# A change to a kernel

A Trainium2 kernel in raw Bass. Each change is traced through the code before it is run; then its result is given, and at the end why.

## The inputs

From the reference program:

~~~python
D_MODEL = 2048
BATCH = 1
SEQ = 256
DEPTH = 1
GRID_W = 64
CTX_LEN = 256
HA = 8
DK_A = 128
DV_A = 128
WK_A = HA * DK_A
WA = HA * DV_A
CHUNK_A = 64
POOL_WINDOWS = (2, 4, 8, 16)
N_POOL = 4
POOL_GW = 256
WB = N_POOL * POOL_GW
HQ = 8
HKV = 2
GQ = HQ // HKV
HD = 128
WC = HQ * HD
WINDOW = 128
BLOCK_Q = 128
ROPE_THETA = 10000.0
N_BRANCH = 3
BRANCH_W = 1024
D_FF = 4 * D_MODEL
N_ADA = 6
LN_EPS = 1e-5
RMS_EPS = 1e-6
ALPHA = (2.0 * DEPTH) ** 0.25
BETA = (8.0 * DEPTH) ** -0.25
COL_AQ = 0
COL_AI = COL_AQ + WK_A
COL_AG = COL_AI + WA
COL_AFF = COL_AG + WA
COL_AFB = COL_AFF + WK_A
COL_B = COL_AFB + WK_A
COL_CQ = COL_B + WB
COL_CK = COL_CQ + WC
COL_CV = COL_CK + HKV * HD
COL_GATE = COL_CV + HKV * HD
N_COLS = COL_GATE + N_BRANCH * D_MODEL
kernel_name = 'hybrid_dit_hgrn2_pool_swa_trunk'
_drawn_inputs = setup_inputs
def setup_inputs(seed: int = 0) -> dict:
    key = jax.random.key(seed)
    ks = jax.random.split(key, 20)
    def nrm(k, shape, s):
        return jax.random.normal(k, shape, jnp.float32) * s
    return {
        'x': nrm(ks[0], (BATCH, SEQ, D_MODEL), 1.0),
        'c': nrm(ks[1], (BATCH, D_MODEL), 1.0),
        'ctx': nrm(ks[2], (BATCH, CTX_LEN, D_MODEL), 1.0),
        'c_ctx': nrm(ks[3], (D_MODEL,), 1.0),
        'w_ada': nrm(ks[4], (DEPTH, D_MODEL, N_ADA * D_MODEL), 0.3 * D_MODEL ** -0.5),
        'b_ada': nrm(ks[5], (DEPTH, N_ADA * D_MODEL), 0.02),
        'w_in': nrm(ks[6], (DEPTH, D_MODEL, N_COLS), D_MODEL ** -0.5),
        'hgrn_lb': nrm(ks[7], (DEPTH, 2, WK_A), 0.1),
        'hgrn_norm': 1.0 + nrm(ks[8], (DEPTH, WA), 0.1),
        'pool_w': nrm(ks[9], (DEPTH, N_POOL, POOL_GW, POOL_GW), POOL_GW ** -0.5),
        'pool_scale': 1.0 + nrm(ks[10], (DEPTH, WB), 0.1),
        'attn_sink': nrm(ks[11], (DEPTH, HQ), 0.5),
        'w_branch': nrm(ks[12], (DEPTH, N_BRANCH, BRANCH_W, D_MODEL), BRANCH_W ** -0.5),
        'w_out': nrm(ks[13], (DEPTH, D_MODEL, D_MODEL), BETA * D_MODEL ** -0.5),
        'ln1_g': 1.0 + nrm(ks[14], (DEPTH, D_MODEL), 0.1),
        'ln1_b': nrm(ks[15], (DEPTH, D_MODEL), 0.02),
        'w_ff1': nrm(ks[16], (DEPTH, D_MODEL, D_FF), D_MODEL ** -0.5),
        'w_ff2': nrm(ks[17], (DEPTH, D_FF, D_MODEL), BETA * D_FF ** -0.5),
        'ln2_g': 1.0 + nrm(ks[18], (DEPTH, D_MODEL), 0.1),
        'ln2_b': nrm(ks[19], (DEPTH, D_MODEL), 0.02),
    }
def setup_inputs(seed=0):
    import zlib
    import numpy as np
    out = dict(_drawn_inputs(seed))
    spreads = {}
    factors = {'ctx': 8.0,
     'c_ctx': 8.0,
     'b_ada': 3.76,
     'hgrn_norm': 23.758,
     'pool_scale': 8.0,
     'attn_sink': 8.0,
     'ln1_b': 2.745,
     'ln2_b': 2.931}
    for name, (base, spread) in spreads.items():
        noise = np.random.default_rng([zlib.crc32(name.encode()), seed]).standard_normal(out[name].shape)
        drawn = base * np.exp(spread * noise) if base else spread * noise
        out[name] = jnp.asarray(drawn.astype(out[name].dtype))
    for name, factor in factors.items():
        out[name] = (out[name] * factor).astype(out[name].dtype)
    return out
~~~

## The kernel

This version passes the check below. Parts that the changes do not touch are left out, as marked.

~~~python
from contextlib import ExitStack
import numpy as np
import concourse.bass as bass
from concourse import mybir
F32 = mybir.dt.float32
F32R = mybir.dt.float32r
U8 = mybir.dt.uint8
ALU = mybir.AluOpType
ACT = mybir.ActivationFunctionType
AX = mybir.AxisListType.X
P = 128
D = 2048
T = 256
C = 256
KT = D // P
PW = 512
CK = 4
HEADS = 8
# ... lines 19 to 39 left out
class Stream:
# ... lines 41 to 43 left out
        self.split_order, self.halves = [], {}
        self.ring = RAW + EXTRA
        self.slots, self.uses, self.holder = [], [], []
    def add(self, kind, name, n, src, index, halves=2):
        self.place[name, n] = at = len(self.order)
        slot = at % self.ring
        before = [m for m in range(at) if self.slots[m] == slot]
        self.slots.append(slot)
        self.uses.append(len(before) + 1)
        self.holder.append(before[-1] if before else None)
        self.nth[name, n] = self.count[kind]
        self.count[kind] += 1
        self.order.append((kind, name, n, src, index))
        if kind == "s":
            self.split_order.append((name, n))
            first = sum(count for _, count in self.halves.values())
            self.halves[name, n] = (first, halves)
# ... lines 61 to 68 left out
    def split(self, name, n):
        return sum(self.halves[name, n])
# ... lines 71 to 85 left out
    for kt in range(KT):
# ... lines 87 to 90 left out
        if kt in (1, 5, 9, 14):
# ... lines 92 to 113 left out
        for pp in range(4):
# ... lines 115 to 130 left out
ST = stream()
class Panels:
# ... lines 133 to 136 left out
        self.last, self.base, self.before, self.own = {}, {}, {}, {}
    def together(self, banks, order, who):
        for at, (name, n, h) in enumerate(order):
# ... lines 140 to 146 left out
        for name, own in banks.items():
# ... lines 148 to 152 left out
    def add(self, name, first, chunks, banks, who):
        for n in range(first, first + chunks):
            for h in range(2):
                if n == first + chunks - 1 and h == 1:
                    self.base[name, first] = self.blocks
                    self.blocks += len(banks)
                    self.last[ST.half(name, n, h)] = ("blk_done", self.blocks)
                else:
                    self.used += 1
                    self.last[ST.half(name, n, h)] = ("w_used", self.used)
        self.before[name, first] = [self.bank.get(b) for b in banks]
        self.own[name, first] = self.emptied[who]
        for b in banks:
            self.emptied[who] += 1
            self.bank[b] = (who, self.emptied[who])
SIDE = ("side 0", "side 1", "side 2", "side 3")
def panels():
    pn = Panels()
    four = (0, 1, 2, 3)
# ... lines 172 to 177 left out
    pn.together({"vals": four, "keys": ("side 2", "side 3")}, order, "A")
    pn.add("vals", 4, 4, four, "A")
    pn.add("cv", 0, 2, (2, 3), "A")
    for it in range(4):
        pn.add("forget", 4 * it, 4, four, "A")
# ... lines 183 to 190 stand in the diff
            pn.add("gates", 24 * j + 6 * pp + 4, 2, (2, 3), "V")
    for i in range(4):
        pn.add("out", 4 * i, 4, (0, 1) if i % 2 == 0 else (2, 3), "V")
    for f in range(4):
        for i in range(4):
            pn.add("mlp", 32 * f + 4 * i, 4, (four, SIDE)[i % 2], "V")
        for i in range(4):
            pn.add("mlp", 32 * f + 16 + 4 * i, 4, (0, 1) if i % 2 == 0 else (2, 3), "V")
    return pn
PN = panels()
def build(nc, vecs, cst, rcnt, masks, xT, xtok, rows, w_ad1, w_ada, w_in, w_ck, w_cv, pool_w, w_br, w_out, w_f1, w_f2, outT):
    weights_of = {"w_ad1": w_ad1, "w_ada": w_ada, "w_in": w_in, "w_ck": w_ck, "w_cv": w_cv, "w_br": w_br, "w_out": w_out,
                  "w_f1": w_f1, "w_f2": w_f2}
    with ExitStack() as ctx:
        KB = 1024
# ... lines 206 to 208 left out
        def at(name, shape, off, dt=F32):
            return nc.alloc_sbuf_tensor_at(name, shape, dt, offset=base + int(off))
        slots = [at(f"raw{n}", [P, CK, PW], off * KB)
                 for n, off in enumerate((0, 8, 16, 24, 160, 168, 184, 208))]
        whi = at("whi", [P, 4, 2, PW], 32 * KB, F32R)
        wlo = at("wlo", [P, 4, 2, PW], 48 * KB, F32R)
        whi_end = at("whi_end", [P, 4, 2, PW], 128 * KB, F32R)
        wlo_end = at("wlo_end", [P, 4, 2, PW], 144 * KB, F32R)
        HALVES = ST.split(*ST.split_order[-1])
# ... lines 218 to 243 left out
        ya = ctx_half("ya", 8, HEADS)
        cq = ctx_half("cq", 24, HEADS)
        xb = ctx_half("xb", 16, HEADS)
# ... lines 247 to 288 left out
        ks = at("ks", [P, 2, T], 160 * KB)
        pin = at("pin", [P, 2, 272], 168 * KB)
        win = [at("win0", [P, 2, 272], 168 * KB + 2304), at("win1", [P, 2, 272], 168 * KB + 4608)]
        pd = at("pd", [P, HEADS, T], 176 * KB)
# ... lines 293 to 298 stand in the diff
        asum_hi = at("asum_hi", [P, PW], 216 * KB + 4 * K_COS, F32R)
        onesR = at("onesR", [P, P], 216 * KB + 4480, F32R)
        sg = at("sg", [P, 2, PW], 212 * KB)
        sq = at("sq", [P, 4, T], 212 * KB)
# ... lines 303 to 317 left out
        main = ctx.enter_context(nc.psum_tensor("main", [P, 4, 512], F32))
        side = ctx.enter_context(nc.psum_tensor("side", [P, 4, 512], F32))
        ADA_PS = 448
        def sem(name):
            return ctx.enter_context(nc.semaphore(name))
# ... lines 323 to 325 left out
        ended = {"w_used": sem("w_used"), "blk_done": sem("blk_done")}
        w_used, blk_done = ended["w_used"], ended["blk_done"]
        freed = {"A": sem("freed_by_act"), "V": sem("freed_by_dve")}
        (vec_in, mods_in, cst_in, mask_in, pool_ld, ax_ld, g1_ld, ln_ld, g2_ld, stored, silu_sig, silu_in, silu_hi, am_out, am_used,
# ... lines 330 to 342 stand in the diff
        def level_blocks(t, h):
            return t.rearrange("p e (n a h) -> p (e n) a h", a=2, h=h)
        def keys_of(unit):
            return slice(384, 512) if unit % 2 == 0 else slice(256, 384)
        def heads_of(it, b):
            first = (it % 2) * PW + HD * b
            return slice(first, first + HD)
        def cols(n):
            return slice(PW * n, PW * (n + 1))
# ... lines 352 to 359 left out
        def _(sp):
            for n, (kind, name, k, src, index) in enumerate(ST.order):
# ... lines 362 to 365 left out
                if ST.holder[n] is not None:
# ... lines 367 to 369 left out
                    elif was == "s":
                        sp.wait_ge(lo_made, ST.split(old, o))
# ... lines 372 to 384 left out
            for q in (1, 3):
                sp.wait_ge(y_out, q + 1)
                sp.dma_start(outT[0, :, cols(q)], res[:, 0, cols(q)]).then_inc(stored, 16)
            for n, q in enumerate((3, 2)):
                sp.wait_ge(row_out, n + 1)
                sp.dma_start(outT[1, :, cols(q)], res[:, 1, cols(q)]).then_inc(stored, 16)
            sp.wait_ge(y_out, 5)
            sp.dma_start(outT[1, :, cols(0)], res[:, 1, cols(0)]).then_inc(stored, 16)
        @block.scalar
        def _(act):
            A = nc.scalar.activation
            drain = nc.scalar.drain
            def split(name, n, halves=None):
                slot = ST.slot(name, n)
                act.wait_ge(raw_full[slot], ST.full(name, n))
                for h in halves or ST.halves_of(name, n):
                    q = ST.half(name, n, h)
                    if half_before(q):
                        which, count = half_before(q)
                        act.wait_ge(ended[which], count)
                    nc.scalar.copy(half_at(q)[0], slots[slot][:, 2 * h:2 * h + 2]).then_inc(hi_made, 1)
# ... lines 406 to 408 left out
            def blk(name, first, b):
                act.wait_ge(blk_done, PN.base[name, first] + b + 1)
# ... lines 411 to 413 left out
            A(sm[:].rearrange("p v k -> p (v k)"), vv[:, V_C:V_C + 2 * KT], ACT.Sigmoid).then_inc(silu_sig, 1)
            act.wait_ge(silu_in, 1)
            act.wait_ge(cleared, 1)
            nc.scalar.copy(sR[:, :, 0:2], sm[:].rearrange("p v k -> p k v")).then_inc(silu_hi, 1)
            def sums_out(n):
# ... lines 419 to 421 left out
                nc.scalar.copy(am[:, n % 2, 0:256], side[:, 1, 256 * (n % 2):256 * (n % 2) + 256]).then_inc(am_out, 1)
# ... lines 423 to 429 left out
            for kt in range(KT):
                sums_out(kt)
                modulated(kt)
                if kt == 0:
                    act.wait_ge(vals_in, 16)
                    nc.scalar.copy(whi[:, 0], slots[ST.slot("vals", 0)][:, 0:2]).then_inc(hi_made, 1)
# ... lines 436 to 444 left out
            def values_out(t):
                for b in range(4):
                    blk("vals", 4 * t, b)
                    nc.scalar.copy((vc, vl)[b // 2][:, b % 2, PW * t:PW * (t + 1)],
                                   main[:, b]).then_inc(freed["A"], 1)
            split("vals", 4)
            values_out(0)
            for b in range(2):
                blk("keys", 0, b)
                nc.scalar.copy(ak[:, b], side[:, 2 + b]).then_inc(freed["A"], 1)
# ... lines 455 to 459 left out
            for b in range(2):
                blk("cv", 0, b)
                nc.scalar.copy(av[:, 2 * b:2 * b + 2].rearrange("p a n -> p (a n)"),
                               main[:, 2 + b]).then_inc(freed["A"], 1)
            def key_copy(it):
                act.wait_ge(key_tr, it + 1)
                nc.scalar.copy(kcT[:], side[:, 0:2].rearrange("p a b -> p (a b)")).then_inc(key_cp, 1)
            def state_copy(it):
                act.wait_ge(st_ps, it + 1)
                nc.scalar.copy(st[:, 4 * it:4 * it + 4].rearrange("p a b -> p (a b)"), side[:, 2]).then_inc(st_cp, 1)
            def gate_log(it, b):
# ... lines 471 to 476 left out
                A(L[:], L[:], ACT.Ln, bias=1.0).then_inc(z_log, 1)
            def gate_keys(it, b):
                act.wait_ge(z_arg, it * 4 + b + 1)
                A(kctx[:, b], zLs[b % 2][:, 0:C], ACT.Exp).then_inc(key_in, 1)
            act.wait_ge(cleared, 2)
            nc.scalar.preload_act_table_set("natural_log_exp_and_others")
            for it in range(4):
# ... lines 484 to 493 left out
                for b in range(4):
# ... lines 495 to 499 left out
                    nc.scalar.copy(z4[:, b], main[:, b]).then_inc(freed["A"], 1)
            for k in range(8):
# ... lines 502 to 510 left out
                if k == 3:
                    for b in range(4):
                        blk("query", 0, b)
                        nc.scalar.copy(q_t[:, b], main[:, b, 0:T]).then_inc(freed["A"], 1)
# ... lines 515 to 518 left out
            def inverse_rms(i):
                nc.scalar.preload_act_table_set("natural_log_exp_and_others")
                act.wait_ge(o_ms, i + 1)
                A(o_r[i], side[:, 0:2].rearrange("p a (c b) -> p (a c) b", b=T), ACT.Ln, scale=4.0 / HD,
                  bias=4.0 * RMS_EPS)
                drain()
                A(o_r[i], o_r[i], ACT.Exp, scale=-0.5).then_inc(o_rs, 1)
                nc.scalar.preload_act_table_set("exp_and_others")
            def level_scores(i, k):
                act.wait_ge(lv_sc, i * 9 + k + 1)
                if i:
                    act.wait_ge(o_ps, i)
                for tile in range(2):
                    half = 1 - tile if LEVELS[k] == 128 else tile
# ... lines 533 to 541 stand in the diff
                nc.scalar.copy(ks[64:128, 0], ak[0:64, h, C:]).then_inc(at_sw, 1)
            nc.scalar.preload_act_table_set("exp_and_others")
            for i in range(2):
                for k in range(12):
# ... lines 546 to 565 stand in the diff
                        A(lv[1][:, 1], lf[:, 4 * i + 8:4 * i + 12], ACT.Exp).then_inc(o_exp, 1)
# ... lines 567 to 572 stand in the diff
                nc.scalar.copy(yR[j % 2][:, :, 0], (ya, xb, cq)[j]).then_inc(y_hi, 1)
            def sum_high(n):
                act.wait_ge(at_rot, 2)
                act.wait_ge(ada_used, n * 4 + 4)
                if n > 8:
                    act.wait_ge(asum_ps, n)
                nc.scalar.copy(asum_hi[:], asum[:]).then_inc(sum_hi, 1)
            def scores_high(h):
                act.wait_ge(at_rot, h + 1)
                nc.scalar.copy(q_hi[:], qr[:])
                nc.scalar.copy(k_hi[:], ak[:, h]).then_inc(qk_hi, 1)
            def gate_out(j, pp):
                first = 24 * j + 6 * pp
                for t in range(2):
                    blk("gates", first, t)
                    A(sg[:, t], main[:, t], ACT.Tanh, scale=0.5).then_inc(freed["A"], 1)
            def attended(h, e):
                act.wait_ge(at_o, h * 4 + e + 1)
                nc.scalar.copy(cq[:, h * 4 + e], side[:, 3, 0:T]).then_inc(at_y, 1)
            def attend(h, k):
                u, odd = divmod(k - ATTEND[h] - 2, 2)
                if not odd and 0 <= u < 8:
                    act.wait_ge(at_max, h * 8 + u + 1)
                    c = col[:, u % 2]
                    A(pr[:, u % 2], side[:, u % 2], ACT.Exp, bias=c[:, 2:3], scale=SCALE, accum_out=c[:, 3:4])
                    sink = h * 4 + (V_SINK + u // 2)
                    A(c[:, 4:5], vv[:, sink:sink + 1], ACT.Exp, bias=c[:, 2:3]).then_inc(at_exp, 1)
                u, odd = divmod(k - ATTEND[h] - 4, 2)
                if not odd and 0 <= u < 8:
                    act.wait_ge(at_tr, h * 8 + u + 1)
                    nc.scalar.copy(prT[:, (u // 2) % 2, :, (u % 2) * P:(u % 2 + 1) * P],
# ... lines 604 to 607 left out
            def pools_out():
                for b in range(8):
                    act.wait_ge(pool_ps, b // 2 * 2 + 2 if b < 6 else b + 1)
                    A(xb[:, b], side[:, (b % 7) // 2, (b % 7) % 2 * T:(b % 7) % 2 * T + T], ACT.Identity,
                      scale=vv[:, V_PSC + b:V_PSC + b + 1]).then_inc(pool_y, 1)
# ... lines 613 to 641 left out
            def merged_hi(pp):
                act.wait_ge(m_tr, pp + 1)
                src = side[:, 2 * (pp % 2):2 * (pp % 2) + 2].rearrange("p a (c b) -> p (a c) b", b=T)
                nc.scalar.mul(mR[:, 4 * pp:4 * pp + 4, 0], src, 0.5).then_inc(m_hi, 1)
            for pp in range(4):
                for k in range(6):
# ... lines 648 to 654 left out
                    if pp < 2 and k == 4:
                        act.wait_ge(ax_ld, 16)
                        nc.scalar.mul(ax[:, pp], ax[:, pp], ALPHA).then_inc(ax_in, 1)
            nc.scalar.preload_act_table_set("natural_log_exp_and_others")
            for n in range(15):
                split_after("out", n)
                if n == 0:
                    act.wait_ge(blk_done, PN.base["gates", 70] + 2)
# ... lines 663 to 665 left out
            def inverse_std(n, t):
                act.wait_ge(var_in, 2 * n + t + 1)
                A(rs[:, t:t + 1], mv[:, t, 1:2], ACT.Ln, bias=LN_EPS)
                drain()
                A(rs[:, t:t + 1], rs[:, t:t + 1], ACT.Exp, scale=-0.5).then_inc(rs_out, 1)
            inverse_std(0, 0)
            act.wait_ge(nm_out, 1)
# ... lines 673 to 676 left out
            def h2_high(q, own, nth):
                act.wait_ge(h2_tr, nth + 1)
                if q >= 2:
                    act.wait_ge(h2_lo, 2 * q + 2)
# ... lines 681 to 686 left out
                affine(h2[:, 4 * q + 1, 0], 1).then_inc(h2_hi, 1)
# ... lines 688 to 690 left out
                affine(h4[:, q % 2, 3], 3).then_inc(h2_hi, 1)
            def hidden_in(f, i):
                if f or i:
                    act.wait_ge(hid_lo, 4 * f + i)
                for b in range(4):
                    blk("mlp", 32 * f + 4 * i, b)
                    nc.scalar.copy(sq[:, b], (main, side)[i % 2][:, b, 0:T]).then_inc(hid_in, 1)
            def hidden_high(f, i):
                act.wait_ge(hid_pos, 4 * f + i + 1)
                A(hid[:, 4 * i:4 * i + 4, 0], sq[:], ACT.Square).then_inc(hid_hi, 1)
# ... lines 701 to 712 left out
            for f in range(4):
                for n in range(32):
# ... lines 715 to 722 left out
                    if f == 1 and n == 1:
                        act.wait_ge(x1_done, 1)
# ... lines 725 to 727 left out
            act.wait_ge(y_out, 1)
            act.dma_start(outT[0, :, cols(0)], res[:, 0, cols(0)]).then_inc(stored, 16)
            act.wait_ge(y_out, 3)
            act.dma_start(outT[0, :, cols(2)], res[:, 0, cols(2)]).then_inc(stored, 16)
            inverse_std(1, 1)
            for n, q in enumerate((3, 2, 1)):
                act.wait_ge(scaled, n + 1)
                nc.scalar.copy(res[:, 1, cols(q)], side[:, q]).then_inc(row_out, 1)
            act.wait_ge(row_out, 3)
# ... lines 737 to 739 left out
        def _(pool):
            nc.gpsimd.memset(sR[:].rearrange("p k n -> p (k n)"), 0.0).then_inc(cleared, 1)
            pool.wait_ge(mask_in, 16)
            nc.gpsimd.tensor_copy(mk[:], mk_in[:]).then_inc(cleared, 1)
            TT = nc.gpsimd.tensor_tensor
# ... lines 745 to 780 left out
            def rotate(h):
# ... lines 782 to 788 left out
                TT(qr[:], cq[:, 4 * h:4 * h + 4], cos4, ALU.mult)
# ... lines 790 to 795 left out
            def scores_low(h):
                pool.wait_ge(qk_hi, h + 1)
                TT(q_lo[:], qr[:], q_hi[:].bitcast(F32), ALU.subtract)
                TT(k_lo[:, h], ak[:, h], k_hi[:].bitcast(F32), ALU.subtract).then_inc(qk_lo, 1)
            def group_values(h):
                nc.gpsimd.tensor_copy(avg[:], av[:, :, HD * h:HD * (h + 1)]).then_inc(at_v, 1)
            rotate(0)
            scores_low(0)
            pool.wait_ge(o_ps, 2)
            group_values(0)
            def merge(j, pp):
                for t in range(2):
                    drain()
                    pool.wait_ge(freed["V"], PN.own["gates", 24 * j + 6 * pp + 4] + t + 1)
                    rows_m = m_t[:, t, cols(pp)].rearrange("p (a b) -> p a b", b=C)
# ... lines 811 to 813 left out
            for n in range(4):
                x2 = xb[:, 2 * n:2 * n + 2]
                drain()
                nc.gpsimd.tensor_copy(pin[:, :, 8:8 + T], x2)
                src, lo, hi = pin, 0, 272
                for step in range(n + 1):
# ... lines 820 to 822 left out
                    lo, hi = lo + left, hi - right
                    drain()
                    TT(win[step % 2][:, :, lo:hi], src[:, :, lo - left:hi - left], src[:, :, lo + right:hi + right],
# ... lines 826 to 842 left out
            for n in range(16):
                pool.wait_ge(hid_hi, n + 1)
# ... lines 845 to 847 left out
                TT(hid[:, own, 1], sq[:], hid[:, own, 0].bitcast(F32), ALU.subtract).then_inc(hid_lo, 1)
        @block.vector
        def _(dve):
            TT, TS, STT = nc.vector.tensor_tensor, nc.vector.tensor_scalar, nc.vector.scalar_tensor_tensor
            drain = nc.vector.drain
            def split(name, n, halves=None):
                slot = ST.slot(name, n)
                for h in halves or ST.halves_of(name, n):
                    q = ST.half(name, n, h)
                    dve.wait_ge(hi_made, q + 1)
                    TT(half_at(q)[1], slots[slot][:, 2 * h:2 * h + 2], half_at(q)[0].bitcast(F32),
                       ALU.subtract).then_inc(lo_made, 1)
# ... lines 860 to 862 left out
            def blk(name, first, b):
                dve.wait_ge(blk_done, PN.base[name, first] + b + 1)
# ... lines 865 to 877 left out
            def sum_low(n):
                dve.wait_ge(sum_hi, n - 7)
                TT(asum_lo[:], asum[:], asum_hi[:].bitcast(F32), ALU.subtract).then_inc(sum_lo, 1)
# ... lines 881 to 965 left out
            for b in range(4):
                blk("query", 4, b)
                nc.vector.tensor_copy(q_t[:, 4 + b], main[:, b, 0:T]).then_inc(freed["V"], 1)
# ... lines 969 to 975 left out
            def level_scores(i, k):
# ... lines 977 to 980 left out
                    dve.wait_ge(lv_cp, i * 9 + 2)
                for tile in range(2):
                    src = side[:, 2 * (k % 2) + tile].rearrange("p (e t) -> p e t", e=4)
# ... lines 984 to 989 stand in the diff
                drain()
                for e in range(4):
                    last = STT(ya[:, i * 4 + e], o_r[i][:, e], vv[:, i * 4 + (V_NORM + e):i * 4 + (V_NORM + e + 1)],
                               ya[:, i * 4 + e], ALU.mult, ALU.mult)
                last.then_inc(y_done, 1)
            for i in range(2):
                for k in range(12):
                    if 1 <= k < 10:
                        level_operands(i, k - 1)
                    split_after("mix", 12 * i + k)
                    if i == k == 0:
                        dve.wait_ge(asum_ps, 8)
                        dve.wait_ge(cleared, 2)
# ... lines 1003 to 1006 left out
                    if k == 10:
                        dve.wait_ge(o_exp, i + 1)
                        q4 = q_t[:, 4 * i:4 * i + 4]
                        TT(lv[1][:, 0], lv[1][:, 0], q4, ALU.mult)
# ... lines 1011 to 1026 stand in the diff
            nc.vector.tensor_copy(onesR[:], ones[:])
            STT(shift[:], sc2, 1.0, l1b, ALU.add, ALU.mult)
            drain()
            TT(sh2, sh2, shift[:], ALU.add)
            STT(sc2, sc2, 1.0, l1g, ALU.add, ALU.mult)
            def branch_low(j):
                dve.wait_ge(y_hi, j + 1)
                TT(yR[j % 2][:, :, 1], (ya, xb, cq)[j], yR[j % 2][:, :, 0].bitcast(F32),
                   ALU.subtract).then_inc(y_lo, 1)
            def branch_out(j, pp):
                first = 24 * j + 6 * pp + 4
                for t in range(2):
                    dve.wait_ge(freed["A"], PN.own["gates", first - 4] + t + 1)
                    blk("gates", first, t)
                    if j == 0:
                        STT(m_t[:, t, cols(pp)], sg[:, t], 1.0, main[:, 2 + t], ALU.add,
                            ALU.mult).then_inc(freed["V"], 1)
                    else:
# ... lines 1045 to 1047 left out
                        STT(gz[:, 2 * t:2 * t + 2], as_rows(sg[:, t]), 1.0, as_rows(main[:, 2 + t]),
                            ALU.add, ALU.mult).then_inc(freed["V"], 1)
# ... lines 1050 to 1073 left out
                    TS(c[:, 2:3], c[:, 1:2], -1.0, None, ALU.mult).then_inc(at_max, 1)
            for j in range(2):
                for k in range(24):
# ... lines 1077 to 1082 stand in the diff
                        ada_sum(done)
                        done += 1
                    if j and k % 12 == 9:
                        sum_low(8 + k // 12)
# ... lines 1087 to 1091 left out
            def merged_lo(pp):
                dve.wait_ge(m_hi, pp + 1)
                src = side[:, 2 * (pp % 2):2 * (pp % 2) + 2].rearrange("p a (c b) -> p (a c) b", b=T)
                STT(mR[:, 4 * pp:4 * pp + 4, 1], src, 0.5, mR[:, 4 * pp:4 * pp + 4, 0].bitcast(F32),
                    ALU.mult, ALU.subtract).then_inc(m_lo, 1)
# ... lines 1097 to 1112 left out
            def out_rows(i, t):
                blk("out", 4 * i, t)
                out = res[:, t, cols(i)]
                TT(out.rearrange("p (a b) -> p a b", b=C), as_rows(main[:, 2 * (i % 2) + t]), in_rows(g1b, i),
                   ALU.mult).then_inc(freed["V"], 1)
# ... lines 1118 to 1121 left out
                if i == 3:
                    drain()
                    nc.vector.bn_aggr(mv[:, t], stat[:, t].rearrange("p a b -> p (a b)")).then_inc(var_in, 1)
            for n in range(15):
                split_after("out", n)
                if n == 0:
                    merged_lo(3)
                    dve.wait_ge(ax_in, 2)
# ... lines 1130 to 1136 left out
            dve.wait_ge(rs_out, 1)
            TS(nm[:, 0:1], mv[:, 0, 0:1], -1.0, rs[:, 0:1], ALU.mult, ALU.mult).then_inc(nm_out, 1)
            def h2_low(q, own, nth):
                src = side[:, 2 * (q % 2):2 * (q % 2) + 2].rearrange("p a (c b) -> p (a c) b", b=T)
                dve.wait_ge(h2_hi, 2 * nth + 1)
# ... lines 1142 to 1147 left out
                for h in range(2):
                    if h:
                        dve.wait_ge(h2_hi, 2 * nth + 2)
                    two = slice(4 * q + 2 * h, 4 * q + 2 * h + 2)
                    TT(h2[:, two, 1, own], h4[:, q % 2, 2 * h:2 * h + 2, own], h2[:, two, 0, own].bitcast(F32),
                       ALU.subtract).then_inc(h2_lo, 1)
            def hidden_out(f, i):
                for b in range(4):
                    dve.wait_ge(hid_in, 16 * f + 4 * i + b + 1)
                    TT(sq[:, b], sq[:, b], (main, side)[i % 2][:, b, T:2 * T], ALU.add).then_inc(freed["V"], 1)
                drain()
                nc.vector.tensor_scalar_max(sq[:], sq[:], 0.0).then_inc(hid_pos, 1)
            def ff_out(f, i, t):
                blk("mlp", 32 * f + 16 + 4 * i, t)
                src, out = main[:, 2 * (i % 2) + t], acc[:, t, cols(i)]
                if f == 0:
                    nc.vector.tensor_copy(out, src).then_inc(freed["V"], 1)
                elif f < 3:
                    TT(out, out, src, ALU.add).then_inc(freed["V"], 1)
                else:
                    out = res[:, t, cols(i)]
                    TT(out, src, g2b[:, cols(i)], ALU.mult).then_inc(freed["V"], 1)
            def ff_rows(i, t):
# ... lines 1171 to 1175 left out
                if i == 3:
                    drain()
                    nc.vector.bn_aggr(mv[:, t], stat[:, t].rearrange("p a b -> p (a b)")).then_inc(var_in, 1)
            def last_rows(t):
                dve.wait_ge(rs_out, 3)
                for q in range(4):
# ... lines 1182 to 1185 left out
                    STT(out, out, rs[:, t:t + 1], lnb[:, cols(q)], ALU.mult, ALU.add).then_inc(y_out, 1)
            def residual_rows(t, i):
# ... lines 1188 to 1194 left out
                if t == 1 and i == 3:
                    last.then_inc(x1_done, 1)
# ... lines 1197 to 1206 left out
            dve.wait_ge(rs_out, 2)
# ... lines 1208 to 1251 left out
            def centre(q):
                out = res[:, 1, cols(q)]
                return STT(out, out, mv[:, 1, 0:1], lng[:, cols(q)], ALU.subtract, ALU.mult)
            centre(3).then_inc(centred, 1)
            dve.wait_ge(rs_out, 4)
            TS(diag[:], cs[:, K_ID:K_ID + P], rs[:, 1:2], None, ALU.mult).then_inc(diag_made, 1)
            centre(2).then_inc(centred, 1)
            centre(1).then_inc(centred, 1)
# ... lines 1260 to 1262 left out
            STT(out, out, rs[:, 1:2], lnb[:, cols(0)], ALU.mult, ALU.add).then_inc(y_out, 1)
        @block.tensor
        def _(pe):
            mm = nc.tensor.matmul
            def bank(name, first, b):
                need = PN.before[name, first][b]
                if need:
                    pe.wait_ge(freed[need[0]], need[1])
            def half_ready(name, n, h):
                q = ST.half(name, n, h)
                pe.wait_ge(lo_made, q + 1)
                return q % 4
            def three(out, w_hi, w_lo, x_hi, x_lo, start, stop):
# ... lines 1276 to 1281 stand in the diff
                        if ready is not None:
                            ready(n, h)
                        par = half_ready(name, first + n, h)
# ... lines 1285 to 1295 stand in the diff
                            last.then_inc(w_used, 1)
# ... lines 1297 to 1304 stand in the diff
                for b in blocks:
                    if n == 0 and h == 0:
                        bank(name, first, b)
                    for j in range(2):
                        kt = 4 * n + 2 * h + j
                        mm(parts(ps, b)[:, :, TILES[0]], w_hi[:, j, P * b:P * (b + 1)], h2[:, kt, :, TILES[0]],
                           start=kt == 0, stop=False, skip_group_check=True)
            def wide(name, first, ps, ready=None, between=lambda k: None, apart=0):
                for n in range(4):
                    for h in range(2):
# ... lines 1315 to 1317 left out
                        w_hi, w_lo = half_at(ST.half(name, first + n, h))
                        for b in range(4):
                            if n == 0 and h == 0 and not apart:
                                bank(name, first, b)
                            for j in range(2):
                                kt, own = 4 * n + 2 * h + j, slice(P * b, P * (b + 1))
                                if n < apart:
                                    mm(parts(ps, b)[:, :, TILES[1]], w_hi[:, j, own], h2[:, kt, :, TILES[1]],
                                       start=False, stop=False, skip_group_check=True)
                                else:
                                    mm(ps[:, b], w_hi[:, j, own], h2[:, kt].rearrange("p v t -> p (v t)"),
                                       start=kt == 0, stop=kt == 15, skip_group_check=True)
                            for j in range(2):
                                kt, own = 4 * n + 2 * h + j, slice(P * b, P * (b + 1))
# ... lines 1332 to 1338 left out
            def tokens(name, first, chunks, banks, x, ready=None, between=lambda k: None, apart=0, second=None):
                def half(n, h, t):
                    half_ready(name, first + n, h)
                    w_hi, w_lo = half_at(ST.half(name, first + n, h))
# ... lines 1343 to 1407 left out
            def value_unit(kt, b):
# ... lines 1409 to 1411 left out
                par = half_ready("vals", n, h)
# ... lines 1413 to 1420 left out
            def key_unit(kt, b):
                n, j = kt // 4, kt % 4
                par = half_ready("keys", n, 0)
                w_hi, w_lo = (w[:, par].rearrange("p a (c n) -> p (a c) n", c=2) for w in (whi, wlo))
# ... lines 1425 to 1477 left out
            def ada_spread(n):
# ... lines 1479 to 1481 left out
                pe.wait_ge(sum_lo, n - 7)
                mm(side[:, 2], onesR[:], asum_hi[:], start=True, stop=False)
                mm(side[:, 2], onesR[:], asum_lo[:], start=False, stop=True).then_inc(asum_ps, 1)
            for n in range(4, 8):
                for h in range(2):
                    par = half_ready("vals", n, h)
                    for b in range(4):
                        value_block("vals", n % 4, h, b, par, 4 * (n // 4))
                    if h == 0 and n == 6:
                        pe.wait_ge(freed["A"], PN.own["keys", 0] + 2)
                        ada_turn(0)
            for n in range(2):
                for h in range(2):
                    par = half_ready("cv", n, h)
                    w_hi, w_lo = (w[:, par].rearrange("p a (c n) -> p (a c) n", c=2) for w in (whi, wlo))
                    for b in range(2):
                        if n == 0 and h == 0:
                            bank("cv", 0, b)
                        for j in range(4):
                            kt = 8 * n + 4 * h + j
                            x, start, stop = (hC, hL)[b], kt == 0, kt == KT - 1
                            for tile in range(2):
                                out, own = main[:, 2 + b, 256 * tile:256 * (tile + 1)], slice(P * tile, P * (tile + 1))
                                mm(out, x[:, kt, 0, own], w_hi[:, j], start=start and tile == 0, stop=False,
                                   skip_group_check=tile == 1)
                                mm(out, x[:, kt, 0, own], w_lo[:, j], start=False, stop=False,
                                   skip_group_check=tile == 1)
                                last = mm(out, x[:, kt, 1, own], w_hi[:, j], start=False, stop=stop,
                                          skip_group_check=tile == 1)
# ... lines 1511 to 1599 left out
            def attend(h, k):
                u, odd = divmod(k - ATTEND[h], 2)
                if not odd and 0 <= u < 8:
                    if u == 0:
                        pe.wait_ge(qk_lo, h + 1)
# ... lines 1605 to 1613 left out
                    mm(side[:, u % 2], q_lo[:, u // 2, own], k_hi[:], start=False, stop=True).then_inc(at_sc, 1)
# ... lines 1615 to 1655 left out
            def merged(pp):
                pe.wait_ge(m_done, 8 + 2 * pp + 2)
                if pp >= 2:
                    pe.wait_ge(m_lo, pp - 1)
# ... lines 1660 to 1668 left out
                last.then_inc(m_tr, 1)
# ... lines 1670 to 1799 left out
~~~

## The check

Each version is built for the chip and then run in the instruction-level simulator with its race detector on. The run must end, and the outputs must be finite and agree with the reference within bounds. A version can fail by a data race, a semaphore race, a deadlock, NaN or inf, wrong values, a read of memory that it has not written, or a refusal by the build. The simulator fills memory that was never written with NaN and refuses most reads of bytes that still belong to an earlier tile.

## Change 1, to the kernel above

~~~diff
--- before.py
+++ after.py
@@ -183,8 +183,8 @@
     pn.add("query", 0, 4, four, "A")
     pn.add("query", 4, 4, four, "V")
     for i in range(2):
-        for n, who in enumerate("VAV"):
-            pn.add("mix", 12 * i + 4 * n, 4, four, who)
+        for n in range(3):
+            pn.add("mix", 12 * i + 4 * n, 4, four, "A")
     for j in range(3):
         for pp in range(4):
             pn.add("gates", 24 * j + 6 * pp, 4, (0, 1), "A")
@@ -293,6 +293,7 @@
         ax = at("ax", [P, 2, D], 192 * KB)
         o_s = [cq[:, 4:8], lv[1][:, 0]]
         o_r = [xb[:, 4:8], lv[1][:, 1]]
+        zz = at("zz", [P, 4, 2 * T], 208 * KB)
         avg = at("avg", [P, 4, HD], 208 * KB)
         asum = at("asum", [P, PW], 210 * KB)
         asum_lo = at("asum_lo", [P, PW], 210 * KB, F32R)
@@ -330,13 +331,13 @@
          mods_made, h_hi, h_lo, z_log, z_arg, key_in, key_tr, key_cp, st_ps, st_cp, asum_ps, bc_used, lv_arg,
          lv_exp, lv_op, lv_sc, lv_cp, o_exp, o_op, o_ps, o_sq, o_ms, o_rs, y_done, gs_sig, at_sw, at_rot,
          at_v, at_sc, at_max, at_exp, at_norm, at_tr, at_cp, at_o, at_y, y_hi, y_lo, pool_diff, pool_ps, pool_y, m_done,
-         m_tr, m_hi, m_lo, ax_in, var_in, rs_out, nm_out, h2_tr, h2_hi, h2_lo, x1_done, hid_in, hid_pos, hid_hi, hid_lo, y_out, cleared, sum_hi, sum_lo, centred, diag_made, scaled, row_out, vals_in, qk_hi, qk_lo) = (
+         m_tr, m_hi, m_lo, ax_in, var_in, rs_out, nm_out, h2_tr, h2_hi, h2_lo, x1_done, hid_in, hid_pos, hid_hi, hid_lo, y_out, cleared, sum_hi, sum_lo, centred, diag_made, scaled, row_out, vals_in, qk_hi, qk_lo, z_sum, z_used) = (
             sem(x) for x in (
             "vec_in mods_in cst_in mask_in pool_ld ax_ld g1_ld ln_ld g2_ld stored silu_sig silu_in silu_hi am_out am_used "
             "mods_made h_hi h_lo z_log z_arg key_in key_tr key_cp st_ps st_cp asum_ps bc_used lv_arg "
             "lv_exp lv_op lv_sc lv_cp o_exp o_op o_ps o_sq o_ms o_rs y_done gs_sig at_sw at_rot "
             "at_v at_sc at_max at_exp at_norm at_tr at_cp at_o at_y y_hi y_lo pool_diff pool_ps pool_y m_done "
-            "m_tr m_hi m_lo ax_in var_in rs_out nm_out h2_tr h2_hi h2_lo x1_done hid_in hid_pos hid_hi hid_lo y_out cleared sum_hi sum_lo centred diag_made scaled row_out vals_in qk_hi qk_lo").split())
+            "m_tr m_hi m_lo ax_in var_in rs_out nm_out h2_tr h2_hi h2_lo x1_done hid_in hid_pos hid_hi hid_lo y_out cleared sum_hi sum_lo centred diag_made scaled row_out vals_in qk_hi qk_lo z_sum z_used").split())
         n_done = [sem("n_done_first"), sem("n_done_second")]
         def head_blocks(t, g, h):
             return t[:, 4 * g:4 * g + 4].rearrange("p e (n a h) -> p (e n) a h", a=2, h=h)
@@ -533,9 +534,17 @@
                     last = nc.scalar.copy(pT[:, tile, :, half * P:(half + 1) * P],
                                           side[:, 2 * (k % 2) + tile].rearrange("p (e t) -> p e t", e=4))
                 last.then_inc(lv_cp, 1)
+            def panel_out(n):
+                if n:
+                    act.wait_ge(z_used, n)
+                for b in range(4):
+                    blk("mix", 4 * n, b)
+                    last = nc.scalar.copy(zz[:, b], main[:, b])
+                    last.then_inc(freed["A"], 1)
             def swap(h):
                 g4 = cq[:, 4 * h:4 * h + 4]
                 drain()
+                act.wait_ge(z_used, 3 * h + 2)
                 nc.scalar.copy(qs[0:64], g4[64:128])
                 nc.scalar.copy(qs[64:128], g4[0:64])
                 nc.scalar.copy(ks[0:64, 0], ak[64:128, h, C:])
@@ -546,20 +555,17 @@
                     split_after("mix", 12 * i + k)
                     if i and k == 0:
                         inverse_rms(0)
-                    if k == 3:
-                        for b in range(4):
-                            blk("mix", 12 * i, b)
-                            A(ya[:, i * 4 + b], main[:, b, 0:T], ACT.Tanh, scale=0.5).then_inc(gs_sig, 1)
-                    if k == 7:
-                        for b in range(4):
-                            blk("mix", 12 * i + 4, b)
-                            nc.scalar.copy(cq[:, i * 4 + b], main[:, b, 0:T]).then_inc(freed["A"], 1)
                     if k in (2, 3):
                         level_scores(i, k - 2)
                     if k < 9:
                         act.wait_ge(lv_arg, i * 9 + k + 1)
                         t = lv[k % 2][:].rearrange("p a e t -> p (a e t)")
                         A(t, t, ACT.Exp).then_inc(lv_exp, 1)
+                    if k == 5:
+                        act.wait_ge(z_sum, i + 1)
+                        A(ya[:, 4 * i:4 * i + 4], zz[:, :, 0:T], ACT.Tanh, scale=0.5).then_inc(gs_sig, 1)
+                    if k in (3, 7):
+                        panel_out(3 * i + k // 4)
                     if k == 9:
                         act.wait_ge(lv_sc, i * 9 + 8)
                         A(lv[1][:, 0], lf[:, 4 * i:4 * i + 4], ACT.Exp)
@@ -567,6 +573,7 @@
                     if k == 11:
                         act.wait_ge(o_ps, i + 1)
                         A(o_s[i], side[:, 2:4].rearrange("p a (c b) -> p (a c) b", b=T), ACT.Square).then_inc(o_sq, 1)
+                        panel_out(3 * i + 2)
             swap(0)
             def branch_high(j):
                 act.wait_ge(*((y_done, 2), (pool_y, 8), (at_y, 8))[j])
@@ -984,6 +991,9 @@
                     dst = pT[:, tile, :, tile * P:(tile + 1) * P]
                     last = nc.vector.copy_predicated(dst, mk[:, k - 2:k - 1].to_broadcast([P, 4, P]), src)
                 last.then_inc(lv_cp, 1)
+            def halves(n, out):
+                dve.wait_ge(freed["A"], PN.own["mix", 4 * n] + 4)
+                return TT(out, zz[:, :, 0:T], zz[:, :, T:2 * T], ALU.add)
             def outputs(i):
                 dve.wait_ge(o_rs, i + 1)
                 TT(o_r[i], o_r[i], side[:, 2:4].rearrange("p a (c b) -> p (a c) b", b=T), ALU.mult)
@@ -1011,16 +1021,16 @@
                         TT(lv[1][:, 1], lv[1][:, 1], q4, ALU.mult).then_inc(o_op, 1)
                     if 4 <= k < 11:
                         level_scores(i, k - 2)
-                    if k == 3:
-                        for b in range(4):
-                            blk("mix", 12 * i, b)
-                            dve.wait_ge(gs_sig, i * 4 + b + 1)
-                            STT(ya[:, i * 4 + b], ya[:, i * 4 + b], 1.0, main[:, b, 0:T], ALU.add,
-                                ALU.mult).then_inc(freed["V"], 1)
-                    if k == 11:
-                        for b in range(4):
-                            blk("mix", 12 * i + 8, b)
-                            nc.vector.tensor_copy(xb[:, i * 4 + b], main[:, b, 0:T]).then_inc(freed["V"], 1)
+                    if k == 4:
+                        halves(3 * i, zz[:, :, 0:T]).then_inc(z_sum, 1)
+                    if k == 6:
+                        dve.wait_ge(gs_sig, i + 1)
+                        out = ya[:, 4 * i:4 * i + 4]
+                        STT(out, out, 1.0, zz[:, :, 0:T], ALU.add, ALU.mult).then_inc(z_used, 1)
+                    if k == 8:
+                        halves(3 * i + 1, cq[:, 4 * i:4 * i + 4]).then_inc(z_used, 1)
+                    if i and k == 0:
+                        halves(2, xb[:, 0:4]).then_inc(z_used, 1)
             l1g, l1b = vv[:, V_L1G:V_L1G + KT], vv[:, V_L1B:V_L1B + KT]
             sh2, sc2 = mods2[:, 0:KT], mods2[:, KT:2 * KT]
             drain()
@@ -1077,6 +1087,7 @@
                     split_after("gates", 24 * j + k)
                     if j == k == 0:
                         outputs(1)
+                        halves(5, xb[:, 4:8]).then_inc(z_used, 1)
                     if k == 1:
                         branch_low(j)
                     if j and k % 6 in (0, 2):
@@ -1276,6 +1287,8 @@
                 mm(out, w_hi, x_hi, start=start, stop=False)
                 mm(out, w_hi, x_lo, start=False, stop=False)
                 return mm(out, w_lo, x_hi, start=False, stop=stop)
+            def parts(ps, b):
+                return ps[:, b].rearrange("p (v t) -> p v t", v=2)
             def features(name, first, x, lo, hi, ready=None, between=lambda k: None, middle=lambda k: None):
                 for n in range(4):
                     for h in range(2):
@@ -1285,11 +1298,21 @@
                         for b in range(4):
                             if n == 0 and h == 0:
                                 bank(name, first, b)
-                            for j in range(2):
-                                kt = 4 * n + 2 * h + j
-                                w_hi, w_lo = (w[:, par, j, P * b:P * (b + 1)] for w in (whi, wlo))
-                                last = three(main[:, b, 0:hi - lo], w_hi, w_lo, x[:, kt, 0, lo:hi], x[:, kt, 1, lo:hi],
-                                             kt == 0, kt == 15)
+                            own = slice(P * b, P * (b + 1))
+                            if name == "mix":
+                                for j in range(2):
+                                    kt = 4 * n + 2 * h + j
+                                    mm(parts(main, b), whi[:, par, j, own], x[:, kt, :, lo:hi],
+                                       start=kt == 0, stop=kt == 15, skip_group_check=True)
+                                for j in range(2):
+                                    kt = 4 * n + 2 * h + j
+                                    last = mm(main[:, b, 0:T], wlo[:, par, j, own], x[:, kt, 0, lo:hi],
+                                              start=False, stop=kt == 15, skip_group_check=True)
+                            else:
+                                for j in range(2):
+                                    kt = 4 * n + 2 * h + j
+                                    last = three(main[:, b, 0:hi - lo], whi[:, par, j, own], wlo[:, par, j, own],
+                                                 x[:, kt, 0, lo:hi], x[:, kt, 1, lo:hi], kt == 0, kt == 15)
                             if n == 3 and h == 1:
                                 last.then_inc(blk_done, 1)
                         if n < 3 or h == 0:
@@ -1297,8 +1320,6 @@
                         if h == 0:
                             middle(n)
                     between(n)
-            def parts(ps, b):
-                return ps[:, b].rearrange("p (v t) -> p v t", v=2)
             def ahead(name, first, ps, n, h, blocks):
                 pe.wait_ge(hi_made, ST.half(name, first + n, h) + 1)
                 w_hi, _ = half_at(ST.half(name, first + n, h))
~~~

### Trace

1. Inventory, in the diff's order.
 - `panels()`: all six mix panels on banks 0-3 are emptied by "A"; emptied counts for A and V move.
 - `zz`: [P,4,512] F32, 8192 bytes at 208 KB, ending at 216 KB; overlaps `avg` (208-210), `asum`/`asum_lo` (210-212), `sg`/`sq` (212-216) and raw slot 7.
 - Semaphores `z_sum`, `z_used`.
 - ACT: `panel_out`; a `z_used` wait in `swap`; tanh moves to k=5 and reads `zz`; copies at k=3, 7, 11.
 - DVE: `halves`; adds at k=4, 8, next k=0 and gates k=0; STT at k=6.
 - PE: `parts` moves up; mix writes 512 columns per bank.

2. PE arithmetic. `mm(parts(main, b), whi..., x[:, kt, :, lo:hi], start=kt == 0...)` puts w_hi·x_hi in columns 0-255 and w_hi·x_lo in 256-511; the second matmul adds w_lo·x_hi to 0-255. The old readers took `main[:, b, 0:T]`, so hi-lo is 256; the output is [P,2,256], 512 fp32, exactly one bank. Does splitting the group lose a term? On the first trip kt=0 starts and covers the whole bank, then kt=1 and the two w_lo products accumulate. The Trainium skill's PSUM page says a first matmul clears the bits of its whole bank and later ones add where bits are set; every column was set by kt=0. The last trip runs hi 14, hi 15 with stop, lo 14, lo 15; stop has no hardware effect there and `skip_group_check=True` is on each. `last` is the w_lo matmul of kt=15, so `blk_done` comes after all terms. Adding the halves gives the former three-term sum.

3. Panel keys. The diff's `panel_out(n)` uses `blk("mix", 4 * n, b)`; panels were added at 12i+4n, giving 0, 4, 8, 12, 16, 20. ACT calls n = 3i+k//4: 0 at k=3, 1 at k=7, and 3i+2 at k=11. `own["mix", 4n] + 4` is the A count after four copies. All four copies increment `freed["A"]`, and no DVE mix release remains; `blk` on DVE and the old V increments leave together. Counts agree, since gates also read `PN.own`.

4. The `zz` handshake, i=0. ACT writes panel 0 at k=3. DVE at k=4 waits for four frees, writes the sum in place, z_sum=1. ACT k=5 waits 1, tanh into `ya`, gs_sig=1. DVE k=6 waits gs_sig 1 and reads `zz`. Is that same-engine read of the k=4 sum ordered? z_sum, then gs_sig, then the wait pass through the sum's completion: ordered. STT gives z_used=1. ACT k=7 waits 1 and overwrites; DVE k=8 gives 2; ACT k=11 waits 2; DVE i=1, k=0 gives 3. For i=1 the values are 4 and 5, and gates k=0 gives 6. ACT panels 3, 4, 5 wait 3, 4, 5. Each overwrite follows its reader.

5. Can this cycle? ACT k=5 needs DVE k=4, which needs ACT k=3; DVE k=6 needs ACT k=5; ACT k=7 needs DVE k=6. All step forward. PE chunk 4 needs `panel_out(0)`, whose chunk 3 was split one trip earlier. At k=11 ACT waits `o_ps` before freeing banks for mix 12. If PE issued o_ps only after beginning mix 12, that would hang; the PE lines are left out, so no finding rests on it. DVE supplies `o_op` at k=10, consistent with PE producing it by chunk 11.

6. New destinations. `cq[:, 0:4]` now comes from DVE at z_used 2, and `swap(0)` waits 3·0+2=2; `swap(1)` waits 5, the value after `cq[:, 4:8]`. `o_s[0]` is `cq[:, 4:8]`, rewritten at i=1, k=8. PE must have read o_s[0] for `o_ms` before that, and `panel_out` lies beyond `inverse_rms(0)` in ACT order, so the freed wait carries it. `xb[:, 4:8]` is o_r[0]; halves(5) writes it after `outputs(1)` and long after `outputs(0)`.

7. Sharing with `sg`. ACT writes it only after `blk("gates", 0, t)`. That needs gate chunks 2 and 3 split by DVE, after halves(5) if `split_after(k)` splits the following chunk; the moved blk pattern (panel complete at k=3) matches that reading. `asum` is rewritten by DVE under `if j and k % 6...`, far later. The earlier use of `asum` is behind DVE's `wait_ge(asum_ps, 8)`, whose later `lv_op` reaches ACT through PE's `lv_sc` before `panel_out(0)`.

8. Sharing with `avg`. Pool runs rotate(0), scores_low(0), `wait_ge(o_ps, 2)`, then writes 208-210 KB, which is `zz[:, 0]`. panel_out(5) precedes `swap(0)` and its drain in ACT order, so if rotate(0) waits at_sw (line left out) that write is earlier. Is halves(5)'s read earlier too? scores_low(0) waits `qk_hi`, from ACT's `scores_high(0)`; its call site is left out. By ACT trip k=3 the split of gate chunk 4 needs halves freed by chunk 2, which needs DVE's low split issued after halves(5). A call there or later is ordered; one before it is a race. The printed lines do not settle it.

9. The same chain, if it holds, also covers Pool's pin copy from `xb[:, 4:8]`, now written by halves(5); the copy comes later still on Pool. The former xb copy also depended on ordering not printed here.

10. Any other tenant of 208-216 KB during mix is in left-out declarations. The Pool wait on o_ps 2 before `avg` hints at some earlier reader there, without naming it.

11. Legality. `zz` operands are SBUF, start in one quadrant and share F32 dtype; ACT reads a 512-column PSUM bank; no Pool operand touches PSUM. Tanh sits in the active exp_and_others set, per the Trainium skill's ScalarE page. Two added semaphores are small.

12. Weighing: arithmetic, counts and the handshake all close. The riskiest new access is halves(5)'s read of `zz[:, 0]` against Pool's `avg`, closed by the split chain if scores_high(0) is called at gate trip 3 or later; a data race there, or with a hidden tenant, is the main alternative. The forecast is a pass, with moderate confidence.

Verdict before the run: it passes the check (chance of passing: 62 in 100).

### Result

The version failed with a data race.

~~~text
RaceCondition: Single-core race (core 0)
WRITE(avg_120) without proper synchronization with prior op READ(zz_119) which is DVE instruction #547, but this WRITE is only synchronized with DVE instructions through #546.
Prior Instruction I-4594 : DVE TensorTensor wait:S[freed_by_act]>=56 out=[dt.float32@xb_67_set+2048:[[4096, 128], [512, 4], [1, 256]]] in=[dt.float32@zz_119_set:[[2048, 128], [512, 4], [1, 256]], dt.float32@zz_119_set+256:[[2048, 128], [512, 4], [1, 256]]] op=AluOpType.add  update:S[z_used]++1
Current Instruction I-3345 :  PL TensorCopy wait:S[o_ps]>=2 out=[dt.float32@avg_120_set:[[512, 128], [1, 512]]] in=[dt.float32@av_91_set:[[1024, 128], [256, 4], [1, 128]]]  update:S[at_v]++1
~~~

## Trying a fix

Step 8 named this race: DVE #547 is `halves(5)` reading `zz_119` and incrementing `z_used`; Pool's `avg_120` copy in `group_values(0)` carries `o_ps` 2 and covers DVE only through #546. Pool needs `z_used` 6 there, a wait that also orders step 9's `pin` copy.

~~~diff
--- before.py
+++ after.py
@@ -810,4 +810,5 @@
             scores_low(0)
             pool.wait_ge(o_ps, 2)
+            pool.wait_ge(z_used, 6)
             group_values(0)
             def merge(j, pp):
~~~

The sixth `z_used` increment belongs to `halves(5)`, so Pool's write follows that read and every earlier use of `zz`. That add waits only for ACT's last panel copy and follows `outputs(1)`, neither of which should need `at_v`, so no cycle is expected. What remains is ACT's `sg` write over `zz[:, 2:4]`, ordered only through left-out split lines, or another hidden tenant of 208 to 216 KB. A pass is more likely than not. Chance of passing: 77 in 100.

The patched version passed the check.

The pass confirms that the missing order was Pool's: with the wait for `z_used` 6, the copy into `avg` follows `halves(5)`, though the patched version was not run on a chip. This cures the reported fault and keeps the whole change. It gives up only an overlap of `group_values(0)` with that add. ACT's `sg` write over `zz[:, 2:4]` still has no printed wait for `z_used` 6; a direct one in `gate_out` would stop it resting on left-out split lines.

## Why change 1 failed

The rule comes from the message: an overwrite by another engine must be ordered after the last read of the bytes. In the kernel before the change, panel 5 went from PSUM straight to `xb`, so no `zz` read existed.

A chip could be harmed: the Trainium skill calls unsynchronized access by independent engines a real hazard, and an early write would put sums of `avg` values into `xb[:, 4]`. Not run.

The trace in hindsight. Step 8 reached the right pair and asked the right question, then left it open: "a call there or later is ordered; one before it is a race". Step 12 nevertheless took the read as "closed by the split chain if scores_high(0) is called at gate trip 3 or later" and forecast a pass. It rested on an indirect split chain under a condition whose call site is not printed.

The printed code gave warning. Pool's only printed wait between `scores_low(0)` and `group_values(0)` is `pool.wait_ge(o_ps, 2)`, which fires before `outputs(1)`. ACT's `swap(h)` asks for `3 * h + 2`, at most 5, while the last `zz` read posts 6. No printed wait of the failing version asks for 6. Either `scores_high(0)` is called before gate trip 3, or the chain of step 8 does not carry the order.

Step 9 let the same unproved chain cover the pin copy from `xb[:, 4:8]`. In the patched version that copy sits behind the new wait in Pool's program. The recounts in steps 2 to 4 hold.

To carry over. When a new buffer is laid over bytes that another engine writes later, find the wait, or the chain of waits through other engines, that orders that write after the buffer's last read. Here a direct wait for `z_used` 6 supplies it; an earlier event such as `o_ps` 2 does not, and an indirect chain counts only when each of its links has been found in the code.
